# Reworked input-gain computation in the RG-LRU mixer: square root moved from the scalar engine's Sqrt to a power on GpSimd

A Trainium2 kernel in Tile, reviewed for correctness before it was run.

## The reference

~~~python
import jax, jax.numpy as jnp
from jax import lax
import numpy as np
D_MODEL = 2048
BATCH = 1
SEQ = 256
DEPTH = 2
GRID_W = 64
CTX_LEN = 256
EPS = 1e-6
CONV_W = 4
CONV_LEFT = 2
LRU_WIDTH = D_MODEL // 2
LRU_BLOCKS = 16
LRU_BLOCK = LRU_WIDTH // LRU_BLOCKS
LRU_C = 8.0
HEAD_DIM = 128
ATT_HEADS = D_MODEL // 256
ATT_KV_HEADS = 2
ATT_GROUP = ATT_HEADS // ATT_KV_HEADS
ATT_WIDTH = ATT_HEADS * HEAD_DIM
KV_WIDTH = ATT_KV_HEADS * HEAD_DIM
WINDOW = 128
ATT_BLOCK = 128
ROPE_THETA = 10000.0
SSD_WIDTH = D_MODEL // 2
SSD_HEAD_DIM = 64
SSD_HEADS = SSD_WIDTH // SSD_HEAD_DIM
SSD_GROUPS = 2
SSD_HPG = SSD_HEADS // SSD_GROUPS
SSD_STATE = 128
SSD_CHUNK = 128
SSD_BC = SSD_GROUPS * SSD_STATE
SSD_CONV_CH = SSD_WIDTH + 2 * SSD_BC
MIX_WIDTH = LRU_WIDTH + ATT_WIDTH + SSD_WIDTH
IN_SIZES = (LRU_WIDTH, LRU_WIDTH, ATT_WIDTH, KV_WIDTH, KV_WIDTH, ATT_WIDTH, SSD_CONV_CH, SSD_WIDTH, SSD_HEADS)
IN_WIDTH = sum(IN_SIZES)
kernel_name = "hybrid_lru_swa_ssd_dit_prefix"
def rmsnorm(x, w):
    xf = x.astype(jnp.float32)
    y = xf * lax.rsqrt(jnp.mean(xf * xf, axis=-1, keepdims=True) + EPS)
    return (y * w.astype(jnp.float32)).astype(x.dtype)
def modulation(cond, ada_w, ada_b):
    m = jax.nn.silu(cond) @ ada_w + ada_b
    return jnp.split(m, 3, axis=-1)
def split_cols(p):
    idx, acc = [], 0
    for s in IN_SIZES[:-1]:
        acc += s
        idx.append(acc)
    return jnp.split(p, idx, axis=-1)
def dwconv_centred(x, w, b):
    ch = x.shape[-1]
    y = lax.conv_general_dilated(x, w[:, None, :], window_strides=(1,),
                                 padding=[(CONV_LEFT, CONV_W - 1 - CONV_LEFT)],
                                 dimension_numbers=('NWC', 'WIO', 'NWC'),
                                 feature_group_count=ch)
    return y + b
def maybe_flip(t, rev):
    return jnp.flip(t, axis=1) if rev else t
def rope_2d(n_lat):
    rows = n_lat // GRID_W
    row = jnp.repeat(jnp.arange(rows), GRID_W).astype(jnp.float32)
    col = jnp.tile(jnp.arange(GRID_W), rows).astype(jnp.float32)
    n_freq = HEAD_DIM // 4
    inv = ROPE_THETA ** (-jnp.arange(n_freq, dtype=jnp.float32) / n_freq)
    ang = jnp.concatenate([row[:, None] * inv, col[:, None] * inv], axis=-1)
    return jnp.cos(ang), jnp.sin(ang)
def apply_rope(x, cos, sin):
    x1, x2 = jnp.split(x, 2, axis=-1)
    c = cos[None, :, None, :].astype(x.dtype)
    s = sin[None, :, None, :].astype(x.dtype)
    return jnp.concatenate([x1 * c - x2 * s, x1 * s + x2 * c], axis=-1)
def linear_scan(a, b, reverse):
    def combine(l, r):
        al, bl = l
        ar, br = r
        return al * ar, ar * bl + br
    _, h = lax.associative_scan(combine, (a, b), axis=1, reverse=reverse)
    return h
def rglru_scan(xc, w_a, b_a, w_x, b_x, lam, h0, reverse):
    bsz, L, W = xc.shape
    xf = xc.astype(jnp.float32)
    xb = xf.reshape(bsz, L, LRU_BLOCKS, LRU_BLOCK)
    r = jax.nn.sigmoid(jnp.einsum('blhi,hij->blhj', xb, w_a.astype(jnp.float32)).reshape(bsz, L, W) + b_a)
    i = jax.nn.sigmoid(jnp.einsum('blhi,hij->blhj', xb, w_x.astype(jnp.float32)).reshape(bsz, L, W) + b_x)
    log_a = -LRU_C * r * jax.nn.softplus(-lam.astype(jnp.float32))
    a = jnp.exp(log_a)
    b = jnp.sqrt(-jnp.expm1(2.0 * log_a)) * (i * xf)
    first = L - 1 if reverse else 0
    b = b.at[:, first].add(a[:, first] * h0)
    h = linear_scan(a, b, reverse)
    h_last = h[:, 0] if reverse else h[:, -1]
    return h, h_last
def rglru_mixer(xc, xl, conv_w, conv_b, ga_w, ga_b, gx_w, gx_b, lam):
    xc = dwconv_centred(xc, conv_w, conv_b)
    xl = dwconv_centred(xl, conv_w, conv_b)
    bsz = xl.shape[0]
    outs_c, outs_l = [], []
    for d, rev in enumerate((False, True)):
        h0 = jnp.zeros((bsz, LRU_WIDTH), jnp.float32)
        h_c, hc_last = rglru_scan(xc, ga_w[d], ga_b[d], gx_w[d], gx_b[d], lam[d], h0, rev)
        h_l, _ = rglru_scan(xl, ga_w[d], ga_b[d], gx_w[d], gx_b[d], lam[d], hc_last, rev)
        outs_c.append(h_c)
        outs_l.append(h_l)
    return (outs_c[0] + outs_c[1]).astype(xc.dtype), (outs_l[0] + outs_l[1]).astype(xl.dtype)
def window_attention(qc, kc, vc, ql, kl, vl, sink):
    bsz, S = ql.shape[:2]
    C = kc.shape[1]
    nb = S // ATT_BLOCK
    scale = HEAD_DIM ** -0.5
    sink_f = sink.astype(jnp.float32).reshape(ATT_KV_HEADS, ATT_GROUP)
    qb = ql.reshape(bsz, nb, ATT_BLOCK, ATT_KV_HEADS, ATT_GROUP, HEAD_DIM)
    pad = ((0, 0), (ATT_BLOCK, ATT_BLOCK), (0, 0), (0, 0))
    kp = jnp.pad(kl, pad).reshape(bsz, nb + 2, ATT_BLOCK, ATT_KV_HEADS, HEAD_DIM)
    vp = jnp.pad(vl, pad).reshape(bsz, nb + 2, ATT_BLOCK, ATT_KV_HEADS, HEAD_DIM)
    kb = jnp.concatenate([kp[:, :-2], kp[:, 1:-1], kp[:, 2:]], axis=2)
    vb = jnp.concatenate([vp[:, :-2], vp[:, 1:-1], vp[:, 2:]], axis=2)
    s_lat = jnp.einsum('bnqkgd,bnjkd->bnkgqj', qb, kb).astype(jnp.float32) * scale
    s_ctx = jnp.einsum('bnqkgd,bckd->bnkgqc', qb, kc).astype(jnp.float32) * scale
    qpos = jnp.arange(nb)[:, None] * ATT_BLOCK + jnp.arange(ATT_BLOCK)[None]
    kpos = jnp.arange(nb)[:, None] * ATT_BLOCK - ATT_BLOCK + jnp.arange(3 * ATT_BLOCK)[None]
    rel = qpos[:, :, None] - kpos[:, None, :]
    valid = (jnp.abs(rel) <= WINDOW) & (kpos[:, None, :] >= 0) & (kpos[:, None, :] < S)
    s_lat = jnp.where(valid[None, :, None, None], s_lat, -jnp.inf)
    sink_l = jnp.broadcast_to(sink_f[None, None, :, :, None, None], s_lat.shape[:-1] + (1,))
    p = jax.nn.softmax(jnp.concatenate([s_lat, s_ctx, sink_l], axis=-1), axis=-1)
    nk = 3 * ATT_BLOCK
    p_lat = p[..., :nk].astype(vl.dtype)
    p_ctx = p[..., nk:nk + C].astype(vl.dtype)
    o_l = jnp.einsum('bnkgqj,bnjkd->bnqkgd', p_lat, vb) + jnp.einsum('bnkgqc,bckd->bnqkgd', p_ctx, vc)
    o_l = o_l.reshape(bsz, S, ATT_WIDTH)
    qcg = qc.reshape(bsz, C, ATT_KV_HEADS, ATT_GROUP, HEAD_DIM)
    s_cc = jnp.einsum('bqkgd,bckd->bkgqc', qcg, kc).astype(jnp.float32) * scale
    sink_c = jnp.broadcast_to(sink_f[None, :, :, None, None], s_cc.shape[:-1] + (1,))
    pc = jax.nn.softmax(jnp.concatenate([s_cc, sink_c], axis=-1), axis=-1)[..., :C].astype(vc.dtype)
    o_c = jnp.einsum('bkgqc,bckd->bqkgd', pc, vc).reshape(bsz, C, ATT_WIDTH)
    return o_c, o_l
def ssd_chunked(x, dt, A, Bm, Cm, h0):
    bsz, L = x.shape[:2]
    Q = SSD_CHUNK
    nc = L // Q
    G, R = SSD_GROUPS, SSD_HPG
    x = x.astype(jnp.float32).reshape(bsz, nc, Q, G, R, SSD_HEAD_DIM)
    dt = dt.reshape(bsz, nc, Q, G, R)
    Bm = Bm.astype(jnp.float32).reshape(bsz, nc, Q, G, SSD_STATE)
    Cm = Cm.astype(jnp.float32).reshape(bsz, nc, Q, G, SSD_STATE)
    Acs = jnp.cumsum(dt * A.reshape(G, R), axis=2)
    A_last = Acs[:, :, -1]
    seg = Acs[:, :, :, None] - Acs[:, :, None, :]
    tril = jnp.tril(jnp.ones((Q, Q), bool))[:, :, None, None]
    decay = jnp.exp(jnp.where(tril, seg, -jnp.inf))
    CB = jnp.einsum('bcign,bcjgn->bcijg', Cm, Bm)
    Wm = CB[..., None] * decay * dt[:, :, None]
    y_diag = jnp.einsum('bcijgr,bcjgrp->bcigrp', Wm, x)
    w_state = jnp.exp(A_last[:, :, None] - Acs) * dt
    states = jnp.einsum('bcjgn,bcjgrp->bcgrpn', Bm, x * w_state[..., None])
    def step(h, inp):
        dec, st = inp
        return jnp.exp(dec)[..., None, None] * h + st, h
    h_final, h_in = lax.scan(step, h0, (jnp.moveaxis(A_last, 1, 0), jnp.moveaxis(states, 1, 0)))
    h_in = jnp.moveaxis(h_in, 0, 1)
    y_off = jnp.einsum('bcign,bcgrpn->bcigrp', Cm, h_in) * jnp.exp(Acs)[..., None]
    y = (y_diag + y_off).reshape(bsz, L, SSD_HEADS, SSD_HEAD_DIM)
    return y, h_final
def ssd_prep(xbc, conv_w, conv_b):
    xbc = jax.nn.silu(dwconv_centred(xbc, conv_w, conv_b))
    xs, Bm, Cm = jnp.split(xbc, [SSD_WIDTH, SSD_WIDTH + SSD_BC], axis=-1)
    bsz, L = xs.shape[:2]
    return (xs.reshape(bsz, L, SSD_HEADS, SSD_HEAD_DIM),
            Bm.reshape(bsz, L, SSD_GROUPS, SSD_STATE),
            Cm.reshape(bsz, L, SSD_GROUPS, SSD_STATE))
def ssd_mixer(xbc_c, z_c, dt_c, xbc_l, z_l, dt_l, conv_w, conv_b, dt_bias, A_log, D_skip, norm_w):
    xc, Bc, Cc = ssd_prep(xbc_c, conv_w, conv_b)
    xl, Bl, Cl = ssd_prep(xbc_l, conv_w, conv_b)
    bsz = xl.shape[0]
    Df = D_skip.astype(jnp.float32)[:, None]
    y_c = Df * xc.astype(jnp.float32)
    y_l = Df * xl.astype(jnp.float32)
    for d, rev in enumerate((False, True)):
        A = -jnp.exp(A_log[d].astype(jnp.float32))
        dtc = jax.nn.softplus(dt_c.astype(jnp.float32) + dt_bias[d])
        dtl = jax.nn.softplus(dt_l.astype(jnp.float32) + dt_bias[d])
        h0 = jnp.zeros((bsz, SSD_GROUPS, SSD_HPG, SSD_HEAD_DIM, SSD_STATE), jnp.float32)
        yc_d, hc = ssd_chunked(maybe_flip(xc, rev), maybe_flip(dtc, rev), A,
                               maybe_flip(Bc, rev), maybe_flip(Cc, rev), h0)
        yl_d, _ = ssd_chunked(maybe_flip(xl, rev), maybe_flip(dtl, rev), A,
                              maybe_flip(Bl, rev), maybe_flip(Cl, rev), hc)
        y_c = y_c + maybe_flip(yc_d, rev)
        y_l = y_l + maybe_flip(yl_d, rev)
    y_c = y_c.reshape(bsz, -1, SSD_WIDTH).astype(xbc_c.dtype)
    y_l = y_l.reshape(bsz, -1, SSD_WIDTH).astype(xbc_l.dtype)
    return rmsnorm(y_c * jax.nn.silu(z_c), norm_w), rmsnorm(y_l * jax.nn.silu(z_l), norm_w)
def hybrid_layer(ctx_h, x, c, c_ctx, cos, sin, update_ctx,
                 norm_w, ada_w, ada_b, w_in,
                 lru_conv_w, lru_conv_b, lru_ga_w, lru_ga_b, lru_gx_w, lru_gx_b, lru_lambda,
                 att_q_norm, att_k_norm, att_sink,
                 ssd_conv_w, ssd_conv_b, ssd_dt_bias, ssd_A_log, ssd_D, ssd_norm_w, w_out):
    bsz, S = x.shape[:2]
    C = ctx_h.shape[1]
    shift_l, scale_l, gate_l = modulation(c, ada_w, ada_b)
    shift_c, scale_c, gate_c = modulation(c_ctx, ada_w, ada_b)
    u_l = rmsnorm(x, norm_w) * (1.0 + scale_l[:, None]) + shift_l[:, None]
    u_c = rmsnorm(ctx_h, norm_w) * (1.0 + scale_c) + shift_c
    lx_c, lg_c, q_c, k_c, v_c, ag_c, xbc_c, z_c, dt_c = split_cols(u_c @ w_in)
    lx_l, lg_l, q_l, k_l, v_l, ag_l, xbc_l, z_l, dt_l = split_cols(u_l @ w_in)
    lru_c, lru_l = rglru_mixer(lx_c, lx_l, lru_conv_w, lru_conv_b, lru_ga_w, lru_ga_b,
                               lru_gx_w, lru_gx_b, lru_lambda)
    qc = rmsnorm(q_c.reshape(bsz, C, ATT_HEADS, HEAD_DIM), att_q_norm)
    kc = rmsnorm(k_c.reshape(bsz, C, ATT_KV_HEADS, HEAD_DIM), att_k_norm)
    vc = v_c.reshape(bsz, C, ATT_KV_HEADS, HEAD_DIM)
    ql = apply_rope(rmsnorm(q_l.reshape(bsz, S, ATT_HEADS, HEAD_DIM), att_q_norm), cos, sin)
    kl = apply_rope(rmsnorm(k_l.reshape(bsz, S, ATT_KV_HEADS, HEAD_DIM), att_k_norm), cos, sin)
    vl = v_l.reshape(bsz, S, ATT_KV_HEADS, HEAD_DIM)
    att_c, att_l = window_attention(qc, kc, vc, ql, kl, vl, att_sink)
    ssd_c, ssd_l = ssd_mixer(xbc_c, z_c, dt_c, xbc_l, z_l, dt_l, ssd_conv_w, ssd_conv_b,
                             ssd_dt_bias, ssd_A_log, ssd_D, ssd_norm_w)
    mix_l = jnp.concatenate([lru_l * jax.nn.silu(lg_l), att_l * jax.nn.silu(ag_l), ssd_l], axis=-1)
    x_new = x + gate_l[:, None] * (mix_l @ w_out)
    if update_ctx:
        mix_c = jnp.concatenate([lru_c * jax.nn.silu(lg_c), att_c * jax.nn.silu(ag_c), ssd_c], axis=-1)
        ctx_h = ctx_h + gate_c * (mix_c @ w_out)
    return ctx_h, x_new
def setup_inputs(seed: int = 0) -> dict:
    key = jax.random.key(seed)
    ks = jax.random.split(key, 28)
    f32 = jnp.float32
    nrm = lambda k, shape, s: jax.random.normal(k, shape, f32) * s
    a0 = jax.random.uniform(ks[14], (DEPTH, 2, LRU_WIDTH), f32, 0.9, 0.999)
    s_gate = a0 ** (1.0 / LRU_C)
    lru_lambda = jnp.log(s_gate) - jnp.log1p(-s_gate)
    dt0 = jnp.exp(jax.random.uniform(ks[19], (DEPTH, 2, SSD_HEADS), f32, np.log(1e-3), np.log(1e-1)))
    ssd_dt_bias = dt0 + jnp.log(-jnp.expm1(-dt0))
    ssd_A_log = jnp.log(jax.random.uniform(ks[20], (DEPTH, 2, SSD_HEADS), f32, 1.0, 16.0))
    return {
        'x': nrm(ks[0], (BATCH, SEQ, D_MODEL), 1.0),
        'c': nrm(ks[1], (BATCH, D_MODEL), 1.0),
        'ctx': nrm(ks[2], (BATCH, CTX_LEN, D_MODEL), 1.0),
        'c_ctx': nrm(ks[3], (D_MODEL,), 1.0),
        'norm_w': 1.0 + nrm(ks[4], (DEPTH, D_MODEL), 0.02),
        'ada_w': nrm(ks[5], (DEPTH, D_MODEL, 3 * D_MODEL), 0.5 * D_MODEL ** -0.5),
        'ada_b': nrm(ks[6], (DEPTH, 3 * D_MODEL), 0.01),
        'w_in': nrm(ks[7], (DEPTH, D_MODEL, IN_WIDTH), D_MODEL ** -0.5),
        'lru_conv_w': nrm(ks[8], (DEPTH, CONV_W, LRU_WIDTH), CONV_W ** -0.5),
        'lru_conv_b': nrm(ks[9], (DEPTH, LRU_WIDTH), 0.01),
        'lru_ga_w': nrm(ks[10], (DEPTH, 2, LRU_BLOCKS, LRU_BLOCK, LRU_BLOCK), LRU_BLOCK ** -0.5),
        'lru_ga_b': nrm(ks[11], (DEPTH, 2, LRU_WIDTH), 0.01),
        'lru_gx_w': nrm(ks[12], (DEPTH, 2, LRU_BLOCKS, LRU_BLOCK, LRU_BLOCK), LRU_BLOCK ** -0.5),
        'lru_gx_b': nrm(ks[13], (DEPTH, 2, LRU_WIDTH), 0.01),
        'lru_lambda': lru_lambda,
        'att_q_norm': 1.0 + nrm(ks[15], (DEPTH, HEAD_DIM), 0.02),
        'att_k_norm': 1.0 + nrm(ks[16], (DEPTH, HEAD_DIM), 0.02),
        'att_sink': nrm(ks[17], (DEPTH, ATT_HEADS), 0.5),
        'ssd_conv_w': nrm(ks[18], (DEPTH, CONV_W, SSD_CONV_CH), CONV_W ** -0.5),
        'ssd_conv_b': nrm(ks[21], (DEPTH, SSD_CONV_CH), 0.01),
        'ssd_dt_bias': ssd_dt_bias,
        'ssd_A_log': ssd_A_log,
        'ssd_D': 1.0 + nrm(ks[22], (DEPTH, SSD_HEADS), 0.1),
        'ssd_norm_w': 1.0 + nrm(ks[23], (DEPTH, SSD_WIDTH), 0.02),
        'w_out': nrm(ks[24], (DEPTH, MIX_WIDTH, D_MODEL), MIX_WIDTH ** -0.5),
    }
def reference(x, c, ctx, c_ctx, norm_w, ada_w, ada_b, w_in,
              lru_conv_w, lru_conv_b, lru_ga_w, lru_ga_b, lru_gx_w, lru_gx_b, lru_lambda,
              att_q_norm, att_k_norm, att_sink,
              ssd_conv_w, ssd_conv_b, ssd_dt_bias, ssd_A_log, ssd_D, ssd_norm_w, w_out):
    cos, sin = rope_2d(x.shape[1])
    ctx_h = ctx
    for l in range(DEPTH):
        ctx_h, x = hybrid_layer(
            ctx_h, x, c, c_ctx, cos, sin, l < DEPTH - 1,
            norm_w[l], ada_w[l], ada_b[l], w_in[l],
            lru_conv_w[l], lru_conv_b[l], lru_ga_w[l], lru_ga_b[l], lru_gx_w[l], lru_gx_b[l], lru_lambda[l],
            att_q_norm[l], att_k_norm[l], att_sink[l],
            ssd_conv_w[l], ssd_conv_b[l], ssd_dt_bias[l], ssd_A_log[l], ssd_D[l], ssd_norm_w[l], w_out[l])
    return x
_drawn_inputs = setup_inputs
def setup_inputs(seed=0):
    import zlib
    import numpy as np
    out = dict(_drawn_inputs(seed))
    spreads = {}
    factors = {'norm_w': 4.911,
     'lru_conv_b': 3.542,
     'lru_ga_b': 26.418,
     'lru_gx_b': 23.159,
     'att_q_norm': 8.0,
     'att_k_norm': 8.0,
     'att_sink': 8.0,
     'ssd_conv_b': 30.544,
     'ssd_D': 200.0,
     'ssd_norm_w': 27.443}
    for name, (base, spread) in spreads.items():
        noise = np.random.default_rng([zlib.crc32(name.encode()), seed]).standard_normal(out[name].shape)
        drawn = base * np.exp(spread * noise) if base else spread * noise
        out[name] = __import__('jax').numpy.asarray(drawn.astype(out[name].dtype))
    for name, factor in factors.items():
        out[name] = (out[name] * factor).astype(out[name].dtype)
    return out
~~~

## The kernel before

This version passed the check below.

Parts that the change does not touch are left out, as marked.

~~~python
from contextlib import ExitStack
import numpy as np
import concourse.bass as bass
import concourse.tile as tile
from concourse import mybir
F32 = mybir.dt.float32
F32R = mybir.dt.float32r
AF = mybir.ActivationFunctionType
ALU = mybir.AluOpType
AX = mybir.AxisListType
P = 128
D = 2048
KT = D // P
S = 256
C = 256
T = C + S
DEPTH = 2
EPS = 1e-6
W = 1024
NH = 8
NEG = -1e30
OFF = {"lx": 0, "lg": 1024, "q": 2048, "k": 3072, "v": 3328, "ag": 3584,
       "x": 4608, "B": 5632, "C": 5888, "z": 6144}
DT_OFF = 7168
HEAD = [[("B", 0), ("B", 1), ("C", 0), ("C", 1), ("x", 0), ("x", 1)]] * 2
FILL = [[("x", i) for i in range(2, 6)], []]
DT_BEHIND = (-1, -1)
ROWS = (14, 11)
# ... lines 29 to 41 left out
HALVES = 1
PRM_AT = 4
EARLY = 1
X_LOADS = ((0, 4), (4, 4), (8, 4), (12, 2), (14, 2))
FILLS = {1: 2, 3: 2, 8: 2, 11: 0}
def lead(at):
    return int(np.interp(at, *LEAD)) // 2 * 2
LEAD = ((0, 0.35, 0.8, 2, 3.65, 3.8, 16), (8, 20, 22, 38, 44, 60, 152))
# ... lines 50 to 64 left out
NW = KT * 7 * 8 // 8
CTX_COLS = {"B", "x", "lx", "k", "v"}
OUT_PARTS = (0, 2, 1)
PARAMS = {}
# ... lines 69 to 74 left out
NP_ = _n
CONSTS = {}
# ... lines 77 to 81 left out
NC_ = _n
SHARED = {}
for _tag, _bufs, _roles in [
# ... lines 85 to 87 left out
        ("tc", 3, ("lh0", "lh1", "xs", "stage", "ar2")),
        ("td", 4, ("ao", "xc", "la2", "lgt", "agt", "cth", "diag", "dts", "xw", "dtraw", "rt1", "awsb", "cond32")),
        ("te", 1, ("rb", "ptch", "ssq")),
        ("t4", 3, ("BT", "CT", "Btok", "vh", "vl", "ptlh", "ar0")),
# ... lines 92 to 99 left out
HB = 4
WAIT = {"B": (36.48, 14.89), "C": (28.19, 0.27), "x": (33.09, 10.71), "dt": (16.92, 0.59), "softplus":
# ... lines 102 to 105 left out
class Kernel:
    def __init__(self, ctx, tc, a, out):
        self.tc, self.nc, self.a, self.out = tc, tc.nc, a, out
        def pool(name, **kw):
            return ctx.enter_context(tc.tile_pool(name=name, bufs=1, **kw))
# ... lines 111 to 115 left out
    def t(self, shape, role, bufs=1, dt=F32):
        self.n += 1
        tag, bufs = SHARED.get(role, (role, bufs))
        return self.sb.tile(shape, dt, tag=tag, name=f"{role}_{self.n}", bufs=bufs)
    def mx(self):
        self.n += 1
        return self.ps.tile([P, 512], F32, tag="mx", name=f"mx_{self.n}", bufs=4)
    def acc(self):
        self.n += 1
        return self.ps.tile([P, 512], F32, tag="acc", name=f"acc_{self.n}", bufs=3)
    def mm(self, out, lhsT, rhs, start=True, stop=True, pos=None, side=1, transpose=False):
        n = rhs.shape[-1] if len(rhs.shape) == 2 else rhs.shape[1] * rhs.shape[2]
        if transpose:
            self.nc.tensor.transpose(out=out, in_=lhsT, identity=rhs)
            self.clock += 0.11
            return
        kw = {} if pos is None else {"tile_position": pos}
        self.nc.tensor.matmul(out=out, lhsT=lhsT, rhs=rhs, start=start, stop=stop, **kw)
        passes = 1 if rhs.dtype == F32R else 4
        self.clock += passes * max(n / 2400 + 0.0025, 0.0533) / side
    def spawn(self, gen):
        self.seq += 1
        self._step([0.0, self.seq, gen, None])
    def _step(self, task):
        try:
            d = next(task[2])
        except StopIteration:
            return
        if callable(d):
            task[0], task[3] = self.clock, d
        else:
            task[0], task[3] = self.clock + d, None
        self.tasks.append(task)
    def wait(self, name):
        return WAIT[name][self.l]
    def pump(self):
        while True:
            due = [t for t in self.tasks if t[0] <= self.clock and (t[3] is None or t[3]())]
            if not due:
                return
            t = min(due, key=lambda t: (t[0], t[1]))
            self.tasks.remove(t)
            self._step(t)
    def drain(self, until):
        while not until():
            due = [t for t in self.tasks if t[3] is None or t[3]()]
            t = min(due, key=lambda t: (t[0], t[1]))
            self.tasks.remove(t)
            self.clock = max(self.clock, t[0])
            self._step(t)
    def dram(self, shape, name):
        self.n += 1
        return self.dr.tile(shape, F32, tag=f"{name}_{self.n}", name=f"{name}_{self.n}", bufs=1)
    def par(self, name, i, n=1):
        o, w = PARAMS[name]
        assert i + n <= w
        return self.prm[:, o + i:o + i + n]
    def con(self, name):
        o, w = CONSTS[name]
        return self.cst[:, o:o + w]
    def blocks(self, src, n_tiles):
        nc = self.nc
        for i in range(n_tiles):
            whole = src[i].rearrange("p (b c) -> p b c", b=8)
            for h in range(2):
                part = self.t([P, 4, P], "raw")
                nc.sync.dma_start(out=part, in_=whole[:, 4 * h:4 * h + 4])
                hi = self.t([P, 4, P], "hi", HB, F32R)
                lo = self.t([P, 4, P], "lo", HB, F32R)
                nc.scalar.activation(out=hi, in_=part, func=AF.Copy)
                nc.vector.tensor_tensor(out=lo, in0=part, in1=hi.bitcast(F32), op=ALU.subtract)
                for b in range(4):
                    yield hi[:, b], lo[:, b]
    def mm3(self, acc, block, uh, ul, start, stop):
        hi, lo = block
        self.mm(acc, hi, uh, start, False)
        self.mm(acc, hi, ul, False, False)
        self.mm(acc, lo, uh, False, stop)
    def setup(self):
        nc = self.nc
        self.ones = self.t([P, P], "ones", 1)
        nc.gpsimd.memset(self.ones, 1.0)
        cond = self.t([P, KT, 2], "cond", 1)
        nc.sync.dma_start(out=cond, in_=self.a["cond"].rearrange("p (k c) -> p k c", c=2))
        xs = [self.t([P, 8, 512], "X", 2) for _ in range(2)]
        for k, n in X_LOADS:
            nc.sync.dma_start(out=xs[k // 8][:, k % 8:k % 8 + n], in_=self.a["xT"][:, k:k + n])
        self.cst = self.t([P, NC_], "cst", 1)
        nc.sync.dma_start(out=self.cst[:, :P], in_=self.a["consts"][:, :P])
        self.cond = self.t([P, KT, 2], "condv", 1)
        self.cond32 = self.t([P, KT, 32], "cond32", 1)
        nc.vector.memset(self.cond32, 0.0)
        th = self.t([P, KT, 2], "condt", 1)
        nc.scalar.activation(out=th, in_=cond, func=AF.Tanh, scale=0.5)
        nc.vector.scalar_tensor_tensor(out=th, in0=th, scalar=1.0, in1=cond, op0=ALU.add, op1=ALU.mult)
        nc.vector.tensor_scalar(out=self.cond, in0=th, scalar1=0.5, scalar2=None, op0=ALU.mult)
        nc.vector.tensor_copy(out=self.cond32[:, :, 0:2], in_=self.cond)
        self.eps = {}
        for name, v in (("d", EPS), ("w", EPS), ("h", P * EPS), ("s", 2e-35)):
            e = self.t([P, 1], f"eps{name}", 1)
            nc.vector.memset(e, v)
            self.eps[name] = e
        first = self.t([P, 1], "table", 1)
        nc.scalar.activation(out=first, in_=th[:, 0, 0:1], func=AF.Sqrt, scale=0.0, bias=self.eps["d"])
        acc = self.mx()
        for k in range(0, KT, 2):
            sq = [self.t([P, 512], "sq" if i else "cth") for i in range(2)]
            for i in range(2):
                nc.scalar.activation(out=sq[i], in_=xs[k // 8][:, k % 8 + i], func=AF.Square)
            nc.vector.tensor_tensor(out=sq[0], in0=sq[0], in1=sq[1], op=ALU.add)
            if k == KT - 2:
                yield xs
            self.mm(acc, self.ones, sq[0], k == 0, k == KT - 2)
        self.rbs = self.t([P, 512], "rb")
        nc.scalar.activation(out=self.rbs, in_=acc, func=AF.Sqrt, scale=1.0 / D, bias=self.eps["d"])
        nc.vector.reciprocal(out=self.rbs, in_=self.rbs)
        yield None
        tp = self.ada_acc()
        self.mm(tp[:32, 0:P], self.cond.rearrange("p k c -> p (k c)"), self.con("ident"), transpose=True)
        ct = self.t([32, P], "condt")
        nc.vector.tensor_copy(out=ct, in_=tp[:32, 0:P])
        self.condD = self.dram([KT, 2, P], "condD")
        nc.sync.dma_start(out=self.condD.rearrange("k c p -> (k c) p"), in_=ct)
    def params(self, l):
        nc = self.nc
        prm = self.t([P, NP_], "prm", 2)
        i = nc.sync.dma_start(out=prm, in_=self.a["params"][l])
        if l:
            self.tc.keep_in_program_order(i)
        return prm
    def ada_rows(self, xs, us):
        nc = self.nc
        mod, b0 = self.mods[0], PARAMS["ada_b"][0]
        places = ["ar0"] * 3 + ["ar1"] * 4 + ["ar2"] * 3 + ["ar3"] * 3 + ["ar4"] * 2
        rows, n = [], 0
        while len(rows) < 128:
            role = places[n % len(places)]
            w = 2 if role == "ar0" else 1
            rows.append((role, w))
            rows += [None] * (w - 1)
            n += 1
        for step in range(128):
            q, r = divmod(step, 16)
            half = 2 if q < HALVES else 1
            n = 16 // half
            i = r % n
            if i == 0:
                acc = self.ada_acc()
            if rows[step] is not None:
                role, w = rows[step]
                raw = self.t([P, w, 512], role)
                src = self.a["ada0"][q, r // 2].rearrange("p (r c) -> p r c", r=2)
                nc.sync.dma_start(out=raw, in_=src[:, r % 2:r % 2 + w])
                row = 0
            else:
                row = 1
            for g in range(4):
                k = 2 * i + g // 2 if half == 2 else i
                self.mm(acc[32 * g:32 * g + 32, 0:P], self.cond32[:, k], raw[:, row, g * P:(g + 1) * P],
                        i == 0, i == n - 1, pos=(0, 32 * g), side=3.2)
            yield False
            if i < n - 1:
                continue
            sb = self.t([P, P], "asb")
            nc.scalar.activation(out=sb, in_=acc[:, 0:P], func=AF.Copy)
            yield True
            tp = self.ada_acc()
            self.mm(tp[:, 0:P], sb, self.con("ident"), transpose=True)
            kts = (2 * q, 2 * q + 1) if half == 1 else (2 * q + r // n,)
            for g in range(4):
                c = (g % 2) * KT + kts[g // 2 if half == 1 else 0]
                if half == 1 or g < 2:
                    nc.vector.tensor_scalar(out=mod[:, c], in0=tp[:, 32 * g:32 * g + 2],
                                            scalar1=self.prms[0][:, b0 + c:b0 + c + 1], scalar2=None, op0=ALU.add)
                else:
                    nc.vector.tensor_tensor(out=mod[:, c], in0=tp[:, 32 * g:32 * g + 2], in1=mod[:, c], op=ALU.add)
            us += [self.make_u(k, xs, self.rbs, mod) for k in kts]
            yield True
            yield True
    def ada_acc(self):
        self.n += 1
        return self.ps.tile([P, 512], F32, tag="ada", name=f"ada_{self.n}", bufs=1)
    def ada_wide(self, parts):
        nc = self.nc
        for w in parts:
            l, part = (0, 2) if w == 0 else (1, w - 1)
            conds = 1 if w == 3 else 2
            if w < 3:
                yield lambda: self.core_done
            sums = self.t([P, conds, KT, 4], "wst" if w < 3 else "adas", 1)
            for q in range(4):
                row = [self.t([P, 4, P], "adac") for _ in range(conds)]
                for c in range(conds):
                    nc.sync.dma_start(out=row[c], in_=self.condD[4 * q:4 * q + 4, c].partition_broadcast(P))
# ... lines 310 to 326 left out
            self.ada_done += 1
    def rstd_rows(self, sums, width, n, eps, wait=2.0):
        nc = self.nc
        nt = width // P
# ... lines 331 to 335 left out
        if len(sums) > 1:
# ... lines 337 to 339 left out
            ss = r
        nc.scalar.activation(out=r[:, :nt], in_=ss[:, :nt], func=AF.Sqrt, scale=1.0 / n, bias=eps)
        nc.vector.reciprocal(out=r[:, :nt], in_=r[:, :nt])
        yield wait
        rb = self.mx()
        for j in range(nt):
            self.mm(rb[:, j * P:(j + 1) * P], r[:, j:j + 1].to_broadcast([P, P]), self.con("ident"))
        return rb
    def sumsq(self, x, first, last, pieces=1):
# ... lines 349 to 352 left out
        for o in range(0, w, n):
            nc.scalar.activation(out=sq[:, o:o + n], in_=x[:, o:o + n], func=AF.Square)
        if first or last:
            self.ssq = [sq] if first else self.ssq + [sq]
        else:
            nc.gpsimd.tensor_tensor(out=self.ssq[0], in0=self.ssq[0], in1=sq, op=ALU.add)
    def u_tile(self, shape=(P, 512)):
        return self.t(list(shape), "u", 32, F32R)
# ... lines 361 to 366 left out
    def make_u(self, k, xs, rb, mod):
# ... lines 368 to 370 left out
        nc.vector.scalar_tensor_tensor(out=g, in0=mod[:, KT + k], scalar=1.0,
                                       in1=self.par("norm_w", k).to_broadcast([P, 2]), op0=ALU.add, op1=ALU.mult)
        v = self.t([P, 512], "v", 2)
        hi, lo = self.u_tile(), self.u_tile()
        for c, s in ((1, slice(0, C)), (0, slice(C, T))):
            nc.vector.scalar_tensor_tensor(out=v[:, s], in0=rb[:, s], scalar=g[:, c:c + 1], in1=x[:, s],
                                           op0=ALU.mult, op1=ALU.mult)
            sh = mod[:, k, c:c + 1]
            nc.scalar.activation(out=hi[:, s], in_=v[:, s], func=AF.Identity, bias=sh)
            nc.vector.scalar_tensor_tensor(out=lo[:, s], in0=v[:, s], scalar=sh, in1=hi[:, s].bitcast(F32),
                                           op0=ALU.add, op1=ALU.subtract)
        return hi, lo
    def conv(self, dst, px, w, b, segs):
        nc = self.nc
        nc.scalar.activation(out=dst, in_=px, func=AF.Identity, scale=w(2), bias=b)
        d = dst.rearrange("p (s t) -> p s t", s=segs)
        x = px.rearrange("p (s t) -> p s t", s=segs)
# ... lines 388 to 402 left out
    def ssd_conv(self, i, px, dst, t0):
# ... lines 404 to 407 left out
        self.conv(v, px, lambda tap: self.scw[:, tap * 12 + i:tap * 12 + i + 1], self.scw[:, 48 + i:49 + i], segs)
        nc.scalar.activation(out=th, in_=v, func=AF.Tanh)
        nc.vector.scalar_tensor_tensor(out=dst, in0=th, scalar=1.0, in1=v, op0=ALU.add, op1=ALU.mult)
    def tok_major(self, src, dst):
# ... lines 412 to 416 left out
    def ssd_in(self, l, kind, i, px, t0):
# ... lines 418 to 425 left out
        else:
            xs = self.t([P, 512], "xs")
            self.ssd_conv(i, px, xs, 0)
            s = C if l else 0
            nc.gpsimd.tensor_scalar(out=self.Y[:, i, s:], in0=xs[:, s:], scalar1=self.par("Drep", i), scalar2=1.0,
                                    op0=ALU.mult, op1=ALU.mult)
            yield self.wait("x")
# ... lines 433 to 460 left out
    def ssd_dt2(self, dts):
# ... lines 462 to 470 left out
        for d in (1, 0):
            b = self.par("dtb", 16 * d, 16)[:, None, :].to_broadcast([P, 4, 16])
            nc.vector.tensor_tensor(out=z[:, d], in0=z[:, 0], in1=b, op=ALU.add)
        zf = z.rearrange("p d c h -> p (d c h)")
# ... lines 475 to 479 left out
        for d in range(2):
            nc.vector.scalar_tensor_tensor(out=v4(dta)[:, d], in0=v4(self.dt)[:, d], scalar=-1.0,
                                           in1=ea[:, None, 16 * d:16 * d + 16].to_broadcast([P, 4, 16]),
                                           op0=ALU.mult, op1=ALU.mult)
        yield self.wait("softplus")
        pc = self.mx()
        for d, tri in enumerate(("trif", "trir")):
            self.mm(pc[:, 64 * d:64 * d + 64], self.con(tri), dta[:, 64 * d:64 * d + 64])
        self.mm(pc[:, P:2 * P], self.ones, dta)
        pt = self.mx()
        for d, tri in enumerate(("trif", "trir")):
            self.mm(pt[64 * d:64 * d + 64, 0:P], dta[:, 64 * d:64 * d + 64], self.con(tri), pos=(0, 64 * d))
        self.nacs = self.t([P, P], "nacs", 1)
        nc.vector.tensor_scalar(out=self.nacs, in0=pc[:, 0:P], scalar1=-1.0, scalar2=None, op0=ALU.mult)
        self.dec = self.t([P, P], "dec", 1)
        nc.scalar.activation(out=self.dec, in_=pc[:, P:2 * P], func=AF.Exp)
        self.wst = self.t([P, P], "wst", 1)
        nc.vector.tensor_tensor(out=self.wst, in0=pc[:, P:2 * P], in1=self.nacs, op=ALU.add)
        nc.scalar.activation(out=self.wst, in_=self.wst, func=AF.Exp)
        nc.vector.tensor_tensor(out=self.wst, in0=self.wst, in1=self.dt, op=ALU.mult)
        at = self.t([P, P], "acsT", 1)
        nc.scalar.activation(out=at, in_=pt[:, 0:P], func=AF.Copy)
        self.acsD = self.dram([P, P], "acsD")
        nc.sync.dma_start(out=self.acsD, in_=at)
        yield self.wait("acs")
        self.ssd_ready += 1
    def softplus(self, z, n, tag):
        nc = self.nc
        e = self.t([P, n], "spe", 1)
        s = self.t([P, n], "sps", 1)
        q = self.t([P, n], "spq", 1)
        r = self.t([P, n], tag, 1)
        nc.scalar.activation(out=e, in_=z, func=AF.Abs)
        nc.scalar.activation(out=e, in_=e, func=AF.Exp, scale=-1.0)
        nc.vector.tensor_scalar(out=s, in0=e, scalar1=2.0, scalar2=None, op0=ALU.add)
        nc.vector.reciprocal(out=s, in_=s)
        nc.vector.tensor_tensor(out=s, in0=s, in1=e, op=ALU.mult)
        nc.vector.tensor_tensor(out=e, in0=s, in1=s, op=ALU.mult)
        nc.vector.tensor_scalar(out=q, in0=e, scalar1=1.0 / 17, scalar2=None, op0=ALU.mult)
        for k in range(7, 0, -1):
            nc.vector.scalar_tensor_tensor(out=q, in0=q, scalar=1.0 / (2 * k + 1), in1=e, op0=ALU.add, op1=ALU.mult)
        nc.vector.scalar_tensor_tensor(out=q, in0=q, scalar=1.0, in1=s, op0=ALU.add, op1=ALU.mult)
        nc.vector.tensor_scalar(out=r, in0=z, scalar1=0.0, scalar2=None, op0=ALU.max)
        nc.vector.scalar_tensor_tensor(out=r, in0=q, scalar=2.0, in1=r, op0=ALU.mult, op1=ALU.add)
        return r
    def ssd_core(self, l):
        yield lambda: self.ssd_ready == 13
        ends = []
        for g in range(2):
            f1, r1 = self.ssd_state(0, g, 0), self.ssd_state(1, g, 1)
            steps = [f1, r1]
            if l == 0:
                steps += [self.ssd_y(g, 0, hh, None, r1) for hh in range(2)]
                steps += [self.ssd_y(g, 1, hh, f1, None) for hh in range(2)]
            f2, r2 = self.ssd_state(0, g, 1, f1, True), self.ssd_state(1, g, 0, r1, True)
            f3, r3 = self.ssd_state(0, g, 2, f2), self.ssd_state(1, g, 3, r2, True)
            steps += [f2, r2, f3]
            steps += [self.ssd_y(g, 3, hh, f3, r2) for hh in range(2)]
            steps += [r3]
            steps += [self.ssd_y(g, 2, hh, f2, r3) for hh in range(2)]
            for step in steps:
                step.begin()
                ends.append(step)
                yield self.wait("core")
                if len(ends) > 1:
                    ends.pop(0).end()
        yield self.wait("core")
        ends.pop(0).end()
        self.core_done = True
    def ssd_state(self, d, g, c, prev=None, in_place=False):
        return State(self, d, g, c, prev, in_place)
    def ssd_y(self, g, c, hh, f, r):
        return Output(self, g, c, hh, f, r)
    def ssd_z(self, l, i, pz, t0):
        nc = self.nc
        th = self.t([P, 512], "cth")[:, t0:]
        zz = self.t([P, 512], "cv")[:, t0:]
        nc.scalar.activation(out=th, in_=pz, func=AF.Tanh, scale=0.5)
        nc.vector.scalar_tensor_tensor(out=zz, in0=th, scalar=1.0, in1=pz, op0=ALU.add, op1=ALU.mult)
        if not self.core_done:
            yield lambda: self.core_done
        y = self.Y[:, i, t0:]
        nc.vector.scalar_tensor_tensor(out=y, in0=y, scalar=0.5, in1=zz, op0=ALU.mult, op1=ALU.mult)
        self.sumsq(y, i == 0, i == 7)
        if i == 7:
            w = 512 - t0
            yield self.wait("z")
            rb = yield from self.rstd_rows(self.ssq, w, W, self.eps["w"])
            for m in range(8):
                y = self.Y[:, m, t0:]
                nc.vector.scalar_tensor_tensor(out=y, in0=rb[:, :w], scalar=self.par("snw", m), in1=y,
                                               op0=ALU.mult, op1=ALU.mult)
            self.parts_done.add(2)
    def lru_begin(self, l):
        nc = self.nc
        o = PARAMS["lam"][0]
        ng = self.t([P, 16], "nlam", 1)
        nc.vector.tensor_scalar(out=ng, in0=self.prm[:, o:o + 16], scalar1=-1.0, scalar2=None, op0=ALU.mult)
        sp = self.softplus(ng, 16, "lsp")
        self.s4 = self.t([P, 16], "s4", 1)
        nc.vector.tensor_scalar(out=self.s4, in0=sp, scalar1=-4.0, scalar2=None, op0=ALU.mult)
        self.gb = self.t([P, 32], "gbh", 1)
        o = PARAMS["gab"][0]
        nc.vector.tensor_scalar(out=self.gb, in0=self.prm[:, o:o + 32], scalar1=0.5, scalar2=None, op0=ALU.mult)
        self.gws = [self.gate_weights(l, 0)]
        self.lruD = self.dram([8, P, 512], "lruD")
    def gate_weights(self, l, m):
        gw = self.t([P, 2, 4, 64], "gw")
        i = self.nc.sync.dma_start(out=gw, in_=self.a["gates"][l, m].rearrange("p (s g j) -> p s g j", s=2, g=4))
        self.tc.keep_in_program_order(i)
        return gw
    def lru_x(self, l, m, px):
        nc = self.nc
        xc = self.t([P, 512], "xc")
        self.conv(xc, px, lambda tap: self.par("lcw", tap * 8 + m), self.par("lcb", m), 2)
        xs = self.t([P, 512], "xsw")
        for r, o in ((0, 64), (64, 0)):
            nc.scalar.activation(out=xs[r:r + 64], in_=xc[o:o + 64], func=AF.Copy)
        gw = self.gws.pop(0)
        if m < 7:
            self.gws.append(self.gate_weights(l, m + 1))
        yield self.wait("lx")
        ab = []
        tl = self.t([P, 2, 512], "ltl", 1)
        for d in range(2):
            if d:
                yield self.wait("lx2")
            th = []
            pg = [self.mx() for _ in range(2)]
            for r, c in ((0, 0), (64, 64), (0, 64), (64, 0)):
                x = xc if r == c else xs
                self.mm(pg[r // 64][c:c + 64], gw[r:r + 64, int(r != c), 2 * d + r // 64], x[r:r + 64], pos=(r, c),
                        side=4)
            for g in range(2):
                t = self.t([P, 512], f"lt{g}", 2)
                nc.scalar.activation(out=t, in_=pg[g], func=AF.Tanh, scale=0.5,
                                     bias=self.gb[:, 16 * g + 8 * d + m:16 * g + 8 * d + m + 1])
                th.append(t)
            tr, ti = th
            s4 = self.s4[:, 8 * d + m:8 * d + m + 1]
            nc.scalar.activation(out=tl[:, d], in_=tr, func=AF.Tanh, scale=s4, bias=s4)
            nc.scalar.activation(out=tr, in_=tr, func=AF.Exp, scale=s4, bias=s4)
            a2 = self.t([P, 512], "la2", 1)
            nc.scalar.activation(out=a2, in_=tr, func=AF.Square)
            nc.vector.scalar_tensor_tensor(out=tl[:, d], in0=a2, scalar=1.0, in1=tl[:, d], op0=ALU.add, op1=ALU.mult)
            nc.vector.scalar_tensor_tensor(out=ti, in0=ti, scalar=1.0, in1=xc, op0=ALU.add, op1=ALU.mult)
            ab.append((tr, ti))
        nc.scalar.activation(out=tl, in_=tl, func=AF.Sqrt, scale=-0.0625, bias=self.eps["s"])
        hs = []
        for d, (tr, ti) in enumerate(ab):
            nc.gpsimd.tensor_tensor(out=ti, in0=ti, in1=tl[:, d], op=ALU.mult)
            h = self.t([P, 512], f"lh{d}", 2)
            if d == 0:
                nc.vector.tensor_tensor_scan(out=h, data0=tr, data1=ti, initial=0.0, op0=ALU.mult, op1=ALU.add)
            else:
                r = lambda x, s: x[:, s:s + 256][:, ::-1]
                nc.vector.tensor_tensor_scan(out=r(h, 0), data0=r(tr, 0), data1=r(ti, 0), initial=0.0, op0=ALU.mult,
                                             op1=ALU.add)
                nc.vector.tensor_tensor_scan(out=r(h, C), data0=r(tr, C), data1=r(ti, C), initial=h[:, 0:1],
                                             op0=ALU.mult, op1=ALU.add)
            hs.append(h)
        s = C if l else 0
        nc.gpsimd.tensor_tensor(out=hs[0][:, s:], in0=hs[0][:, s:], in1=hs[1][:, s:], op=ALU.add)
        self.lru_h[m] = hs[0]
    def lru_g(self, l, m, pg, t0):
        nc = self.nc
        th = self.t([P, 512], "lgt", 1)[:, t0:]
        nc.scalar.activation(out=th, in_=pg, func=AF.Tanh, scale=0.5)
        nc.vector.scalar_tensor_tensor(out=th, in0=th, scalar=1.0, in1=pg, op0=ALU.add, op1=ALU.mult)
        yield lambda: m in self.lru_h
        h = self.lru_h.pop(m)[:, t0:]
        nc.gpsimd.tensor_tensor(out=h, in0=h, in1=th, op=ALU.mult)
        nc.sync.dma_start(out=self.lruD[m, :, t0:], in_=h)
        if m == 7:
            self.parts_done.add(0)
    def att_begin(self, l):
        self.kT, self.masks = {}, {}
        for tri, role in (("trif", "nacs"), ("trir", "dec")):
            self.masks[tri] = m = self.t([P, P], role, 1)
            self.nc.vector.tensor_scalar(out=m, in0=self.con(tri), scalar1=1.0, scalar2=-NEG, op0=ALU.subtract,
                                         op1=ALU.mult)
        self.vh, self.vl = self.t([P, 4, 256], "vh", dt=F32R), self.t([P, 4, 256], "vl", dt=F32R)
        self.attD = self.dram([8, P, 512], "attD")
    def rope(self, dst, src):
        nc = self.nc
        t1 = self.t([P, S], "rt1", 1)
        for o in (0, 64):
            half, other = slice(o, o + 64), slice(64 - o, 128 - o)
            nc.vector.tensor_tensor(out=t1[half], in0=src[other], in1=self.con("sin")[other], op=ALU.mult)
        nc.gpsimd.tensor_tensor(out=dst, in0=src, in1=self.con("cos"), op=ALU.mult)
        nc.vector.tensor_tensor(out=dst, in0=dst, in1=t1, op=ALU.add)
    def att_k(self, l, i, pk):
        nc = self.nc
        kw = self.t([P, 512], "qw", 2)
        sq = self.t([P, 512], "sq", 2)
        nc.scalar.activation(out=sq, in_=pk, func=AF.Square)
        nc.scalar.activation(out=kw, in_=pk, func=AF.Copy, scale=self.par("kn", 0))
        yield self.wait("k0")
        rb = yield from self.rstd_rows([sq], 512, P, self.eps["d"], self.wait("k1"))
        nc.vector.tensor_tensor(out=kw, in0=rb, in1=kw, op=ALU.mult)
        yield self.wait("k2")
        self.rope(kw[:, C:], kw[:, C:])
        kh, kl = self.t([P, 512], f"kh{i}", dt=F32R), self.t([P, 512], f"kl{i}", dt=F32R)
        nc.scalar.activation(out=kh, in_=kw, func=AF.Copy)
        nc.vector.tensor_tensor(out=kl, in0=kw, in1=kh.bitcast(F32), op=ALU.subtract)
        self.kT[i] = kh, kl
        yield self.wait("k3")
        self.kv_ready += 1
    def att_v(self, l, i, pv):
        nc = self.nc
        v = self.t([P, 512], "qw", 2)
        nc.scalar.activation(out=v, in_=pv, func=AF.Copy)
        yield self.wait("v")
        tp = self.mx()
        for c in range(4):
            self.mm(tp[:, c * P:(c + 1) * P], v[:, c * P:(c + 1) * P], self.con("ident"), transpose=True)
        src = tp.rearrange("p (c t) -> p c t", c=4)
        o = slice(i * P, (i + 1) * P)
        nc.scalar.activation(out=self.vh[:, :, o], in_=src, func=AF.Copy)
        nc.vector.tensor_tensor(out=self.vl[:, :, o], in0=src, in1=self.vh[:, :, o].bitcast(F32), op=ALU.subtract)
        self.kv_ready += 1
    def att_q(self, l, h, pq, t0):
        nc = self.nc
        kv = h // 4
        tiles = range(t0 // P, 4)
        qw = self.t([P, 512], "qw", 2)
        sq = self.t([P, 512], "sq", 2)
        nc.scalar.activation(out=sq[:, t0:], in_=pq, func=AF.Square)
        nc.scalar.activation(out=qw[:, t0:], in_=pq, func=AF.Copy, scale=self.par("qn", 0))
        yield self.wait("q0")
        ss = self.mx()
        for j in tiles:
            self.mm(ss[:, j:j + 1], sq[:, j * P:(j + 1) * P], self.ones[:, 0:1])
        j0 = t0 // P
        sc = self.t([P, 4], "qsc", 2)
        nc.scalar.activation(out=sc[:, j0:], in_=ss[:, j0:4], func=AF.Sqrt, bias=self.eps["h"])
        nc.vector.reciprocal(out=sc[:, j0:], in_=sc[:, j0:])
        self.rope(qw[:, C:], qw[:, C:])
        qh, ql = self.t([P, 512], "qh", dt=F32R), self.t([P, 512], "ql", dt=F32R)
        nc.scalar.activation(out=qh[:, t0:], in_=qw[:, t0:], func=AF.Copy)
        nc.vector.tensor_tensor(out=ql[:, t0:], in0=qw[:, t0:], in1=qh[:, t0:].bitcast(F32), op=ALU.subtract)
        yield self.wait("q1")
        yield lambda: self.kv_ready == 4
        st = {}
        if t0 == 0:
            pc = self.mx()
# ... lines 726 to 745 left out
        es = self.t([P, 4], "qes", 2)
        nc.scalar.activation(out=es[:, j0:], in_=ngm[:, j0:], func=AF.Exp, bias=sink)
        rs = self.t([P, 4], "qrs", 2)
        pr = {}
        for j in tiles:
            w = 256 if j < 2 else 512
            p = self.t([P, 512], "prob", 4)[:, :w]
            nc.scalar.activation(out=p, in_=st[j], func=AF.Exp, scale=sc[:, j:j + 1], bias=ngm[:, j:j + 1],
                                 accum_out=rs[:, j:j + 1])
            pr[j] = p
# ... lines 756 to 761 left out
        for j in tiles:
            nc.gpsimd.tensor_scalar(out=pr[j], in0=pr[j], scalar1=rs[:, j:j + 1], scalar2=1.0, op0=ALU.mult,
                                    op1=ALU.mult)
        yield self.wait("q2" if h < NH - 1 else "q2z")
# ... lines 766 to 789 left out
    def att_g(self, l, h, pg, t0):
        nc = self.nc
        th = self.t([P, 512], "agt", 1)[:, t0:]
        nc.scalar.activation(out=th, in_=pg, func=AF.Tanh, scale=0.5)
        nc.vector.scalar_tensor_tensor(out=th, in0=th, scalar=1.0, in1=pg, op0=ALU.add, op1=ALU.mult)
        yield lambda: h in self.att_o
# ... lines 796 to 835 left out
    def layer(self, l, xs):
# ... lines 837 to 858 left out
        else:
            self.prm = self.prms[1]
            self.rbs = self.t([P, 512], "rb")
            def norm():
                rb = yield from self.rstd_rows(self.ssq, T, D, self.eps["d"])
                us.append(self.make_u(0, xs, rb, mod))
                nc.scalar.activation(out=self.rbs, in_=rb, func=AF.Copy)
# ... lines 866 to 942 left out
        for pi, part in enumerate(OUT_PARTS):
# ... lines 944 to 946 left out
            for m in range(KT):
# ... lines 948 to 961 left out
                if pi == 2:
                    if l == DEPTH - 1:
                        nc.sync.dma_start(out=self.out[m], in_=x[:, C:])
                    else:
                        self.sumsq(x, m == 0, m == KT - 1, 2)
                        if m == KT - 2:
                            early = self.t([P, 1], "table", 1)
                            nc.scalar.activation(out=early, in_=x[:, 0:1], func=AF.Sqrt, scale=0.0, bias=self.eps["d"])
                            self.drain(lambda: self.ada_done == 3)
                        if m % 8 == 7:
# ... lines 972 to 985 left out
class State:
# ... lines 987 to 989 left out
    def begin(self):
        k = self.k
        self.xw = k.t([P, 8, 64], "xw")
        k.nc.vector.tensor_tensor(out=self.xw, in0=h3(k.Xtok[:, self.c, self.g * 512:(self.g + 1) * 512]),
                                  in1=k.wst[:, self.col:self.col + 8, None].to_broadcast([P, 8, 64]), op=ALU.mult)
    def end(self):
        k, nc, g = self.k, self.k.nc, self.g
# ... lines 997 to 1001 left out
        else:
            nc.vector.tensor_tensor(out=h3(h), in0=h3(self.prev.H),
                                    in1=k.dec[:, self.col:self.col + 8, None].to_broadcast([P, 8, 64]), op=ALU.mult)
            nc.vector.tensor_tensor(out=h, in0=st, in1=h, op=ALU.add)
class Output:
    def __init__(self, k, g, c, hh, f, r):
        self.k, self.g, self.c, self.hh, self.f, self.r = k, g, c, hh, f, r
    def begin(self):
# ... lines 1010 to 1028 left out
        for j in range(4):
            f, r = cols[0] + j, cols[1] + j
            nc.scalar.activation(out=e[:, j], in_=bcs[0][:, j], func=AF.Identity, bias=k.nacs[:, f:f + 1])
            nc.vector.scalar_tensor_tensor(out=e[:, j], in0=bcs[1][:, j], scalar=k.nacs[:, r:r + 1], in1=e[:, j],
                                           op0=ALU.add, op1=ALU.min)
            nc.scalar.activation(out=w[:, j], in_=k.cbm[0], func=AF.Copy, scale=k.dt[:, f:f + 1])
            nc.vector.scalar_tensor_tensor(out=w[:, j], in0=k.cbm[1], scalar=k.dt[:, r:r + 1], in1=w[:, j],
                                           op0=ALU.mult, op1=ALU.add)
# ... lines 1037 to 1039 left out
        for bc, state in zip(bcs, (self.f, self.r)):
            if state is not None:
                nc.scalar.activation(out=bc, in_=bc, func=AF.Exp)
                nc.vector.tensor_tensor(out=bc, in0=bc, in1=k.CT[:, g, None, tok].to_broadcast([P, 4, P]), op=ALU.mult)
                self.off.append((bc, state))
    def end(self):
# ... lines 1046 to 1057 left out
_SHAPES = {"consts": (P, NC_), "cond": (P, KT * 2), "xT": (P, KT, T), "params": (DEPTH, P, NP_),
           "ada0": (8, 8, P, 1024), "adaw": (4, 4, KT, P, 512), "w_in": (DEPTH, NW, P, 1024), "wdt": (DEPTH, P, KT * 16),
           "gates": (DEPTH, 8, P, 512), "w_out": (DEPTH, 48, P, 1024)}
def _constants():
# ... lines 1062 to 1066 left out
    col = np.tile(np.arange(64), S // 64).astype(np.float32)
# ... lines 1068 to 1114 left out
def kernel(**inputs):
# ... lines 1116 to 1120 left out
    for name, shape in _SHAPES.items():
        assert arrays[name].shape == shape, (name, arrays[name].shape)
        given[f"in_{name}_dram"] = arrays[name]
        aps[name] = nc.dram_tensor(f"in_{name}_dram", shape, F32, kind="ExternalInput").ap()
    out = nc.dram_tensor("out_0_dram", (KT, P, S), F32, kind="ExternalOutput").ap()
# ... lines 1126 to 1132 left out
~~~

## The change

The RG-LRU input gain sqrt(1 - a^2) is rewritten as (1 + a) times the square root of a half-angle tanh. The Square activation, one vector pass per direction and the Sqrt activation can then go. The root becomes one `ALU.pow` on GpSimd over both directions with a constant 0.5 tile as exponent, which leaves only Tanh and Exp from this step on the scalar engine and avoids switches to the Sqrt table set. A new per-channel coefficient `s2` supplies the half-angle argument, and the factor (1 + a) is applied on the vector engine just before the scan input is formed.

~~~diff
--- before.py
+++ after.py
@@ -210,9 +210,9 @@
         nc.vector.scalar_tensor_tensor(out=th, in0=th, scalar=1.0, in1=cond, op0=ALU.add, op1=ALU.mult)
         nc.vector.tensor_scalar(out=self.cond, in0=th, scalar1=0.5, scalar2=None, op0=ALU.mult)
         nc.vector.tensor_copy(out=self.cond32[:, :, 0:2], in_=self.cond)
         self.eps = {}
-        for name, v in (("d", EPS), ("w", EPS), ("h", P * EPS), ("s", 2e-35)):
+        for name, v in (("d", EPS), ("w", EPS), ("h", P * EPS), ("s", 2e-35), ("half", 0.5)):
             e = self.t([P, 1], f"eps{name}", 1)
             nc.vector.memset(e, v)
             self.eps[name] = e
         first = self.t([P, 1], "table", 1)
@@ -577,8 +577,10 @@
         nc.vector.tensor_scalar(out=ng, in0=self.prm[:, o:o + 16], scalar1=-1.0, scalar2=None, op0=ALU.mult)
         sp = self.softplus(ng, 16, "lsp")
         self.s4 = self.t([P, 16], "s4", 1)
         nc.vector.tensor_scalar(out=self.s4, in0=sp, scalar1=-4.0, scalar2=None, op0=ALU.mult)
+        self.s2 = self.t([P, 16], "s2", 1)
+        nc.vector.tensor_scalar(out=self.s2, in0=sp, scalar1=-2.0, scalar2=None, op0=ALU.mult)
         self.gb = self.t([P, 32], "gbh", 1)
         o = PARAMS["gab"][0]
         nc.vector.tensor_scalar(out=self.gb, in0=self.prm[:, o:o + 32], scalar1=0.5, scalar2=None, op0=ALU.mult)
         self.gws = [self.gate_weights(l, 0)]
@@ -615,19 +617,17 @@
                 nc.scalar.activation(out=t, in_=pg[g], func=AF.Tanh, scale=0.5,
                                      bias=self.gb[:, 16 * g + 8 * d + m:16 * g + 8 * d + m + 1])
                 th.append(t)
             tr, ti = th
-            s4 = self.s4[:, 8 * d + m:8 * d + m + 1]
-            nc.scalar.activation(out=tl[:, d], in_=tr, func=AF.Tanh, scale=s4, bias=s4)
+            s4, s2 = (x[:, 8 * d + m:8 * d + m + 1] for x in (self.s4, self.s2))
+            nc.scalar.activation(out=tl[:, d], in_=tr, func=AF.Tanh, scale=s2, bias=s2)
             nc.scalar.activation(out=tr, in_=tr, func=AF.Exp, scale=s4, bias=s4)
-            a2 = self.t([P, 512], "la2", 1)
-            nc.scalar.activation(out=a2, in_=tr, func=AF.Square)
-            nc.vector.scalar_tensor_tensor(out=tl[:, d], in0=a2, scalar=1.0, in1=tl[:, d], op0=ALU.add, op1=ALU.mult)
             nc.vector.scalar_tensor_tensor(out=ti, in0=ti, scalar=1.0, in1=xc, op0=ALU.add, op1=ALU.mult)
             ab.append((tr, ti))
-        nc.scalar.activation(out=tl, in_=tl, func=AF.Sqrt, scale=-0.0625, bias=self.eps["s"])
+        nc.gpsimd.tensor_tensor(out=tl, in0=tl, in1=self.eps["half"][:, :, None].to_broadcast([P, 2, 512]), op=ALU.pow)
         hs = []
         for d, (tr, ti) in enumerate(ab):
+            nc.vector.scalar_tensor_tensor(out=tl[:, d], in0=tr, scalar=1.0, in1=tl[:, d], op0=ALU.add, op1=ALU.mult)
             nc.gpsimd.tensor_tensor(out=ti, in0=ti, in1=tl[:, d], op=ALU.mult)
             h = self.t([P, 512], f"lh{d}", 2)
             if d == 0:
                 nc.vector.tensor_tensor_scan(out=h, data0=tr, data1=ti, initial=0.0, op0=ALU.mult, op1=ALU.add)
~~~

## The check

The check is the build for the chip, then a run in the instruction-level simulator with its race detector on. The run must end, and the outputs must be finite and agree with the reference within bounds. The ways it can end:

A. it passes
B. a data race: two accesses to the same memory (SBUF, PSUM or DRAM) that nothing orders, a PSUM bank conflict among them
C. a semaphore race: a wait that different increments can meet, or an increment or clear that is not ordered with a wait and can change what the wait sees
D. deadlock or hang: instructions wait on each other for ever, whether the build finds the cycle, the simulator stops, or the run times out
E. NaN or inf turns up in an output or on the way
F. wrong values: finite, but they differ from the reference by more than the check allows
G. a read of memory that was never written or still holds another tile's data, or an access out of bounds
H. the build refuses the kernel: no space, an operand or instruction that the hardware rules do not allow, or a check of the builder such as low-precision accumulation
I. the chip stops the program with an error

## The review, before the run

**Numerics, old form.** `sp` is softplus(-lam), which is positive, and `tr` is tanh(z/2). With `s4 = -4*sp`, `s4*tr + s4` equals log a, so `tl` held tanh(log a) < 0. Multiplying by (a^2 + 1) gave expm1(2 log a), which is negative. The old root was `func=AF.Sqrt, scale=-0.0625, bias=self.eps["s"]`. Its negative scale flipped the sign, its 1/16 became 0.25 after the root, and its bias kept the argument above zero.

**Numerics, new form.** The identity holds only with a sign: 1 - a^2 = (1 + a)^2 * (-tanh(log a / 2)). The code sets `s2` with `scalar1=-2.0`, so `func=AF.Tanh, scale=s2, bias=s2` gives tanh(-2*sp*(1 + tr)). An activation computes func(scale*in + bias), as the Trainium skill says in "ScalarE: Activation LUTs". Since 1 + tr > 0 and sp > 0, this is negative for ordinary data. No instruction negates it before `op=ALU.pow` with exponent 0.5.

Take a0 = 0.95 and tr = 0.
- sp = 0.0513/8 = 0.00641, so s2 = -0.01282 and `tl` = -0.01282.
- The power asks for (-0.01282)^0.5, which is NaN in real arithmetic.
- The drawn a0 range of 0.9 to 0.999 gives sp from about 0.000125 to 0.0132, always positive, so essentially every element is affected.

The NaN then goes through `(tr + 1)*tl`, the multiply into `ti`, both scans, `lruD`, the output projection and the residual. Nothing masks it.

**Scale.** If the power used the magnitude, the gain would be 1.9747 * 0.1132 = 0.2236. The old value was 0.25 * 0.2236 = 0.0559. `ti` still carries a factor 2 from `(ti + 1)*xc`, and `lru_g` still carries 2 from `(th + 1)*pg`. The removed 0.25 cancelled both. With `lru_g` unchanged and no host code in the diff, the branch would come out four times too large. That is a second, independent error.

**Ordering on `tl`.** ScalarE writes both halves, GpSimd raises the whole tile in place, VectorE multiplies each half and GpSimd reads it. All accesses go through one tile, so its dependencies order them. The in-place power reads and writes the same elements. Safe.

**`tr`.** Exp writes it; the new vector operation and the scan only read it. Lifetimes match the old code, with two `lt0` and two `lt1` tiles for two directions. Safe.

**Constant tile.** `eps["half"]` is filled by `nc.vector.memset(e, v)` in `setup`, long before use. `[:, :, None].to_broadcast([P, 2, 512])` expands [P,1,1] correctly and matches `tl` at [P,2,512]. No unwritten read.

**Slots and deadlock.** `la2` leaves the shared `td` tag of four slots, which only lowers pressure. `ltl` keeps one slot, and its readers finish within the same generator run. No hand-written semaphore exists in this area, and no new yield or wait is added.

**Space.** `td` remains for its other roles, so removing `la2` frees nothing. The additions are one [P,1] and one [P,16] tile, 68 bytes per partition before padding. A nearly full SBUF could refuse them, but this is unlikely.

**Hardware rules.** All operands of the GpSimd power are in SBUF; the Trainium skill's "GPSIMD Engine Reference" forbids only PSUM there. All operands start at partition 0. Whether the builder accepts `pow` in this two-tensor form is the only build question left.

**PSUM.** `pg` is still read only by the Tanh on ScalarE. Unchanged.

The place that deserves the least trust is the sign of `tl` entering the GpSimd power.

Chances: A 1%, B 1%, C 0.5%, D 1%, E 83%, F 6%, G 0.5%, H 6%, I 1%.

Forecast: E

## The result

The version produced NaN or inf.

~~~text
NonfiniteError: ltl_525_2543 has 65392 nan elements, 99.7802734375%
~~~

## The repair

A later version passed the same check. Against the failing version:

~~~diff
--- before.py
+++ after.py
@@ -205,19 +205,19 @@
         self.cond = self.t([P, KT, 2], "condv", 1)
         self.cond32 = self.t([P, KT, 32], "cond32", 1)
         nc.vector.memset(self.cond32, 0.0)
         th = self.t([P, KT, 2], "condt", 1)
         nc.scalar.activation(out=th, in_=cond, func=AF.Tanh, scale=0.5)
         nc.vector.scalar_tensor_tensor(out=th, in0=th, scalar=1.0, in1=cond, op0=ALU.add, op1=ALU.mult)
         nc.vector.tensor_scalar(out=self.cond, in0=th, scalar1=0.5, scalar2=None, op0=ALU.mult)
         nc.vector.tensor_copy(out=self.cond32[:, :, 0:2], in_=self.cond)
         self.eps = {}
-        for name, v in (("d", EPS), ("w", EPS), ("h", P * EPS), ("s", 2e-35), ("half", 0.5)):
+        for name, v in (("d", EPS), ("w", EPS), ("h", P * EPS), ("s", 2e-35)):
             e = self.t([P, 1], f"eps{name}", 1)
             nc.vector.memset(e, v)
             self.eps[name] = e
         first = self.t([P, 1], "table", 1)
         nc.scalar.activation(out=first, in_=th[:, 0, 0:1], func=AF.Sqrt, scale=0.0, bias=self.eps["d"])
         acc = self.mx()
         for k in range(0, KT, 2):
             sq = [self.t([P, 512], "sq" if i else "cth") for i in range(2)]
             for i in range(2):
@@ -617,19 +617,19 @@
                 nc.scalar.activation(out=t, in_=pg[g], func=AF.Tanh, scale=0.5,
                                      bias=self.gb[:, 16 * g + 8 * d + m:16 * g + 8 * d + m + 1])
                 th.append(t)
             tr, ti = th
             s4, s2 = (x[:, 8 * d + m:8 * d + m + 1] for x in (self.s4, self.s2))
             nc.scalar.activation(out=tl[:, d], in_=tr, func=AF.Tanh, scale=s2, bias=s2)
             nc.scalar.activation(out=tr, in_=tr, func=AF.Exp, scale=s4, bias=s4)
             nc.vector.scalar_tensor_tensor(out=ti, in0=ti, scalar=1.0, in1=xc, op0=ALU.add, op1=ALU.mult)
             ab.append((tr, ti))
-        nc.gpsimd.tensor_tensor(out=tl, in0=tl, in1=self.eps["half"][:, :, None].to_broadcast([P, 2, 512]), op=ALU.pow)
+        nc.scalar.activation(out=tl, in_=tl, func=AF.Sqrt, scale=-0.0625, bias=self.eps["s"])
         hs = []
         for d, (tr, ti) in enumerate(ab):
             nc.vector.scalar_tensor_tensor(out=tl[:, d], in0=tr, scalar=1.0, in1=tl[:, d], op0=ALU.add, op1=ALU.mult)
             nc.gpsimd.tensor_tensor(out=ti, in0=ti, in1=tl[:, d], op=ALU.mult)
             h = self.t([P, 512], f"lh{d}", 2)
             if d == 0:
                 nc.vector.tensor_tensor_scan(out=h, data0=tr, data1=ti, initial=0.0, op0=ALU.mult, op1=ALU.add)
             else:
                 r = lambda x, s: x[:, s:s + 256][:, ::-1]
~~~

## Which parts matter

Each of these was run through the same check:

- only the part of the repair at lines 626 to 626 (from `nc.gpsimd.tensor_tensor(out=tl, in0=tl, in1=self.eps["half"][:, :, Non`) of the failing version: passed the check

## Why

**The fault.** A quantity that is negative or zero by construction is raised to the power 0.5, and nothing negates it first.

`lru_begin` builds `self.s2` with `scalar1=-2.0` from `sp`, a softplus and so positive. `lru_x` then runs `nc.scalar.activation(out=tl[:, d], in_=tr, func=AF.Tanh, scale=s2, bias=s2)`. Its argument is s2*(tr + 1), with s2 < 0 and tr + 1 >= 0, so `tl` is negative or zero. Next comes `nc.gpsimd.tensor_tensor(out=tl, in0=tl, in1=self.eps["half"][:, :, None].to_broadcast([P, 2, 512]), op=ALU.pow)`. For a0 = 0.95 and tr = 0 this asks for (-0.01282)^0.5, which is not a real number.

The removed line held the missing sign. It was `nc.scalar.activation(out=tl, in_=tl, func=AF.Sqrt, scale=-0.0625, bias=self.eps["s"])`, where the minus turned a negative argument positive before the root. The identity needs it too: 1 - a^2 = (1 + a)^2 * (-tanh(log a / 2)).

**The message.** 65392 elements at 99.7802734375% means a total of 65536 = 128 * 512. That is one direction's half of `ltl`, not the whole [P, 2, 512] tile of 131072. The count fits an access to `tl[:, d]`, such as the `scalar_tensor_tensor` that multiplies by (tr + 1) after the power. The message does not name the instruction.

144 elements were not NaN. A likely reason is a gate saturated to tr = -1. Then s2*(-1) + s2 is exactly zero, tanh gives zero, and zero to the power 0.5 is finite. No run shows this.

**A second error behind it.** The old `-0.0625` also gave a factor 0.25 after the root. It cancelled the 2 in `ti` from `(ti + 1)*xc` and the 2 in `lru_g` from `(th + 1)*pg`. The power line has no such factor, so a change of sign alone would leave this branch four times larger than the version that passed. That combination was not run.

**The repair.** The line that replaces the power restores `AF.Sqrt` with `scale=-0.0625` and `bias=self.eps["s"]`. It negates the argument, brings back the 0.25 and adds a small positive bias, which keeps the argument above zero where tanh is zero. After the multiply by (1 + a), the result is 0.25*sqrt(1 - a^2), as in the version before. This single line, applied alone, passed the check, so it is a cure and not a silencing.

Dropping `("half", 0.5)` from the `eps` list only removes a constant no longer used. The rest of the change stays in the passing version: `s2`, the half-angle Tanh, the removed Square, and the (1 + a) multiply moved below the root. None of it was at fault.

The cost is that the root is back on the scalar engine with its Sqrt function, which the change set out to avoid.

**Not settled.** No run shows why the power's own output was not the access reported. Nor does one show whether a negated power with the factor 0.25 restored would pass.

## On a chip

The harm is in the arithmetic of the code, not in a rule of the checker: a root of negative values has no right answer, and even a power that used the magnitude would make this branch four times too large. What the chip's GpSimd returns for `ALU.pow` on a negative base is stated by nothing shown, so NaN there is not established.

## The review in hindsight

The review was right in letter and cause. The deciding step was following the sign: sp positive, `s2` negative, 1 + tr not negative, then "No instruction negates it before `op=ALU.pow` with exponent 0.5." Writing the old and the new formula out in full also showed the lost 0.25, which the passing version restores with the same line.

Two small points. "Since 1 + tr > 0" left out the case in which tr rounds to -1 and the argument is exactly zero; it probably accounts for the 144 elements that were not NaN. The paragraph under The change, not the review, said that one vector pass per direction "can then go", but the diff only moves it: the multiply by (a2 + 1) becomes a multiply by (tr + 1) below the root.

## What to carry to other kernels

When an activation with a scale and bias is replaced by a plain power, list everything that scale and bias did: the sign, the constant factor and the small offset above zero. Give each a new home before the old line goes. Carry the sign of the operand from its coefficients to the root, since an identity that is right up to a sign can give NaN, as it did here in nearly every element reported. Follow constant factors to the place where they cancel, because a NaN can hide a second error of scale.
